# A change to a kernel

A Trainium2 kernel in Tile. Each change is traced through the code before it is run; then its result is given, and at the end why.

## The inputs

From the reference program:

~~~python
D_MODEL = 1024
BATCH = 1
SEQ = 512
DEPTH = 1
DEC_BATCH = 8
DEC_SEQ = 8
PAST_LEN = 1024
PAGE_SIZE = 128
H_RET = 4
DK_RET = D_MODEL // 8
DV_RET = D_MODEL // 8
RET_CHUNK = 128
ROPE_BASE = 10000.0
RET_QK_W = H_RET * DK_RET
RET_V_W = H_RET * DV_RET
ATT_GROUPS = ((128, 1), (512, 4), (2048, 16))
N_GROUPS = 3
H_ATT = 8
DH_ATT = D_MODEL // 16
ATT_SPAN = 128
ATT_QKV_W = N_GROUPS * H_ATT * DH_ATT
ATT_OUT_W = H_ATT * DH_ATT
NEG = -1e30
N_BUCKETS = 32
MAX_DISTANCE = 2048
N_KEYS = 128
N_EXPERTS = N_KEYS * N_KEYS
H_PEER = 8
DK_PEER = 256
TOPK_PEER = 16
PEER_BLOCK = 256
ALPHA = (2 * DEPTH) ** 0.25
BETA = (8 * DEPTH) ** -0.25
LN_EPS = 1e-5
HN_EPS = 1e-6
IN_SPLITS = (RET_QK_W, RET_QK_W, RET_V_W, RET_V_W, ATT_QKV_W, ATT_QKV_W, ATT_QKV_W, D_MODEL, D_MODEL)
IN_COLS = RET_QK_W * 2 + RET_V_W * 2 + ATT_QKV_W * 3 + D_MODEL * 2
kernel_name = "hybrid_retention_dilated_attn_peer_decode_step"
_drawn_inputs = setup_inputs
def setup_inputs(seed: int = 0) -> dict:
    key = jax.random.key(seed)
    ks = jax.random.split(key, 24)
    f32 = jnp.float32
    def nrm(k, shape, s):
        return jax.random.normal(k, shape, f32) * s
    nbuf = [min(w, PAST_LEN) for (w, _) in ATT_GROUPS]
    return {
        "x_prompt": nrm(ks[0], (BATCH, SEQ, D_MODEL), 1.0),
        "x_sample": nrm(ks[1], (DEC_BATCH, DEC_SEQ, D_MODEL), 1.0),
        "state_ret": nrm(ks[2], (DEPTH, DEC_BATCH, H_RET, DK_RET, DV_RET), 0.5),
        "cache_att_w128": nrm(ks[3], (DEPTH, DEC_BATCH, nbuf[0], 2, H_ATT, DH_ATT), 1.0),
        "cache_att_w512": nrm(ks[4], (DEPTH, DEC_BATCH, nbuf[1], 2, H_ATT, DH_ATT), 1.0),
        "cache_att_w2048": nrm(ks[5], (DEPTH, DEC_BATCH, nbuf[2], 2, H_ATT, DH_ATT), 1.0),
        "c_prompt": nrm(ks[6], (BATCH, D_MODEL), 1.0),
        "c_sample": nrm(ks[7], (DEC_BATCH, D_MODEL), 1.0),
        "w_ada": nrm(ks[8], (DEPTH, D_MODEL, 6 * D_MODEL), 0.5 * D_MODEL ** -0.5),
        "b_ada": nrm(ks[9], (DEPTH, 6 * D_MODEL), 0.02),
        "w_in": nrm(ks[10], (DEPTH, D_MODEL, IN_COLS), D_MODEL ** -0.5),
        "w_ret_o": nrm(ks[11], (DEPTH, RET_V_W, D_MODEL), BETA * RET_V_W ** -0.5),
        "w_att_o": nrm(ks[12], (DEPTH, ATT_OUT_W, D_MODEL), BETA * ATT_OUT_W ** -0.5),
        "w_out": nrm(ks[13], (DEPTH, D_MODEL, D_MODEL), BETA * D_MODEL ** -0.5),
        "b_out": nrm(ks[14], (DEPTH, D_MODEL), 0.02),
        "ln1_g": 1.0 + nrm(ks[15], (DEPTH, D_MODEL), 0.02),
        "ln1_b": nrm(ks[16], (DEPTH, D_MODEL), 0.02),
        "peer_wq": nrm(ks[17], (DEPTH, D_MODEL, H_PEER * DK_PEER), D_MODEL ** -0.5),
        "peer_keys": nrm(ks[18], (DEPTH, H_PEER, 2, N_KEYS, DK_PEER // 2), (DK_PEER // 2) ** -0.5),
        "peer_u": nrm(ks[19], (DEPTH, N_EXPERTS, D_MODEL), D_MODEL ** -0.5),
        "peer_v": nrm(ks[20], (DEPTH, N_EXPERTS, D_MODEL), BETA),
        "ln2_g": 1.0 + nrm(ks[21], (DEPTH, D_MODEL), 0.02),
        "ln2_b": nrm(ks[22], (DEPTH, D_MODEL), 0.02),
        "rel_bias": nrm(ks[23], (N_BUCKETS, N_GROUPS * H_ATT), 0.5),
    }
def setup_inputs(seed=0):
    import zlib
    import numpy as np
    out = dict(_drawn_inputs(seed))
    spreads = {}
    factors = {'w_att_o': 3.507, 'b_out': 6.827, 'ln2_g': 2.74, 'ln2_b': 2.828, 'rel_bias': 8.0}
    for name, (base, spread) in spreads.items():
        noise = np.random.default_rng([zlib.crc32(name.encode()), seed]).standard_normal(out[name].shape)
        drawn = base * np.exp(spread * noise) if base else spread * noise
        out[name] = __import__('jax').numpy.asarray(drawn.astype(out[name].dtype))
    for name, factor in factors.items():
        out[name] = (out[name] * factor).astype(out[name].dtype)
    return out
~~~

## The kernel

This version passes the check below. Parts that the changes do not touch are left out, as marked.

~~~python
import math
import numpy as np
import concourse.bass as bass
import concourse.tile as tile
from concourse import mybir
F32 = mybir.dt.float32
F32R = mybir.dt.float32r
BF16 = mybir.dt.bfloat16
I32 = mybir.dt.int32
U32 = mybir.dt.uint32
AF = mybir.ActivationFunctionType
OP = mybir.AluOpType
AX = mybir.AxisListType
D = 1024
NB, TS, L = 8, 8, 512
NS = NB * TS
PAST = 1024
HR, HA, DH, NG = 4, 8, 64, 3
NKEYS = (128, 512, 1024)
DILS = (1, 4, 16)
WINS = (128, 512, 2048)
NEG = -1e30
ALPHA = 2.0 ** 0.25
SEG = (0, 136, 656, 1176)
R1, R2P, R2S, R3P, R3W, R3E = 383, 255, 527, 255, 960, 15
VEC_OFF = ((0,), (R1, R1 + R2P), (R1 + R2P + R2S, R1 + R2P + R2S + R3P, R1 + R2P + R2S + R3P + R3W))
VEC_G = (0, R1, R1 + R2P + R2S, R1 + R2P + R2S + R3P + R3W + R3E)
NVEC = VEC_G[3]
DKS = 128.0 ** -0.5
MINF = -3.0e38
PG = 3
AHEAD = 1
HEAD = 16
ON_ACT = 1
ROWS = 4
RATE = 2.8
KT = 2
SVT = 6
SPT = 1
# ... lines 40 to 45 stand in the diff
EARLY = [[i] for i in range(8)]
QS = "ps"
LGB = 3
# ... lines 49 to 69 left out
    half = 64
# ... lines 71 to 73 left out
def constants():
# ... lines 75 to 78 left out
    for q in range(4):
        r = 32 * q
        e[r, 0] = 1
        for t in range(NS):
# ... lines 83 to 100 left out
    t = np.arange(NS)
# ... lines 102 to 105 left out
    c["c_qdec_s"] = np.broadcast_to(np.tile(qd8, (1, NB))[None], (128, HR, NS))
# ... lines 107 to 142 left out
def prep(inp):
# ... lines 144 to 177 left out
    ks, vs = [], []
    for gi, n in enumerate(("cache_att_w128", "cache_att_w512", "cache_att_w2048")):
# ... lines 180 to 183 left out
        ks.append(c[:, :, 0].transpose(0, 2, 1).reshape(NB, 4, 128, -1).transpose(0, 2, 1, 3))
        vs.append(c[:, :, 1].reshape(NB, -1, 128, 512))
    ks = [np.pad(k, ((0, 0), (0, 0), (0, 0), (0, TS))) for k in ks]
    o["kc"] = np.ascontiguousarray(np.concatenate(ks, 3))
# ... lines 188 to 196 left out
def body(tc, I, O, dbg=None):
    nc = tc.nc
    PE, DVE, ACT, POOL, SP = nc.tensor, nc.vector, nc.scalar, nc.gpsimd, nc.sync
    KQ, VQ = {"p": POOL, "s": SP, "a": ACT}[QS[0]], {"p": POOL, "s": SP, "a": ACT}[QS[1]]
# ... lines 201 to 211 left out
    DR = pool("dram", space=bass.MemoryType.DRAM)
# ... lines 213 to 226 left out
    def const(name, pl=P0, eng=SP):
        a = I[name]
        t = pl.tile(list(a.shape), F32, name="k" + name, tag="k" + name)
# ... lines 230 to 235 left out
    def pair(hi, lo):
        return lambda k, s=slice(None): (hi[k // 4][:, k % 4, s], lo[k // 4][:, k % 4, s])
    c4 = lambda a: a.rearrange("p (c i) -> p c i", c=4)
    def old_rows():
        for b in range(NB):
            for g, n in enumerate((1, 4, 8)):
                rows = NKEYS[g] - TS
                k = rows * 1024 // (16 * n)
                for i in range(n):
                    o = b * NKEYS[g] * 1024 + i * 16 * k
                    yield raw(O[f"ca{g}_s"], o, [[k, 16], [1, k]]), raw(I[f"cache{g}"], o + TS * 1024, [[k, 16], [1, k]])
    old = old_rows()
    def copy_old(n, ins):
        with tc.issue_after(ins):
# ... lines 250 to 254 left out
    def w_raw(pl=W, bufs=RB):
        return pl.tile([128, 1024], F32, name="wraw", tag="wraw", bufs=bufs)
# ... lines 257 to 260 left out
    def split(hi, lo, src):
        ACT.activation(hi, src, AF.Copy)
        return DVE.tensor_tensor(lo, src, fv(hi), op=OP.subtract).ins
    order = []
    def plan(name, c, u, n):
# ... lines 266 to 298 stand in the diff
        plan("w_q_s", c, 0, 4)
    for g in range(NG):
        plan("w_av", g, 0, 4)
        for x in range(8 * g, 8 * g + 8):
            if x not in sum(EARLY, []):
                plan("w_aqk", x // 4, x % 4, 1)
    for z in range(2):
        for u in range(4):
            plan("w_ro_s", u // 2, 2 * (u % 2) + z, 1)
    for name, n in (("w_out", 2), ("w_q", 4)):
        for c in range(n):
            plan(name, c, 0, 4)
    first_x = order.index(("w_ro_s", 0, 0))
# ... lines 312 to 318 stand in the diff
    def load_units():
        while len(raws) < len(order):
            i = len(raws)
            name, c, u = order[i]
            if i < first_x and more and room(True, MORE):
                r, extra = w_raw(more[0], MORE), True
            elif room(False, RB):
                r, extra = w_raw(), False
# ... lines 327 to 333 stand in the diff
                copy_old(CP, ins)
# ... lines 335 to 341 stand in the diff
            parts = w_hi(), w_lo()
            state["split"] = split(*parts, raws[i])
        units.append(tuple(x.rearrange("p (k e) -> p k e", e=e) for x in parts))
    def take(name, c, u, n=2):
        a = state["done"]
        while len(units) < len(order) and sum(not plain(i) for i in range(a, len(units))) < UB:
            load_units()
            if len(units) == len(raws):
                break
            split_unit()
        load_units()
        assert order[a:a + n] == [(name, c, u + i) for i in range(n)] and len(units) >= a + n, (order[a], name, c, u)
        state["done"] += n
        return units[a:a + n]
    def mm3(ps, a, b, first, last):
        PE.matmul(ps, a[0], b[0], start=first, stop=False)
        PE.matmul(ps, a[0], b[1], start=False, stop=False)
        PE.matmul(ps, a[1], b[0], start=False, stop=last)
    def both(w, k, s=slice(None)):
        n = w[0][0].shape[1]
        return tuple(x[:, k % n, s] for x in w[k // n])
# ... lines 363 to 367 left out
    SC = pool("chain", side="right")
    def stacked(name):
        return SC.tile([128, 8, 128], F32R, name=name, tag="stk", bufs=2)
    def stack64(dst, src):
# ... lines 372 to 377 stand in the diff
    SP.dma_start(cst[:, :, 0:9], I["cT"])
    ident = const("c_ident", eng=ACT)
    sel19 = const("c_sel", eng=ACT)
    iota = const("c_iota", eng=ACT)
    ACT.activation(cst[:, :, 0:9], cst[:, :, 0:9], AF.Silu)
    scT = A.tile([128, 8, 65], F32, name="scT")
    shT = A.tile([128, 8, 65], F32, name="shT")
# ... lines 385 to 391 stand in the diff
                PE.matmul(ps[32 * q:32 * q + 32, 0:256], cst[:, 4 * z + q, :], *both(w, 4 * z + q), start=z == 0, stop=z == 1)
        m = pl.tile([106, 256], F32, name="m19", tag="m19", bufs=3)
        o = 512 * c + 256 * half
        SP.dma_start(m[105:106, :], I["b_ada"][:, o:o + 256])
        ACT.activation(m[0:105, :], ps[0:105, 0:256], AF.Copy)
        pt = tr_ps()
        if c < 4:
            for b in range(2):
                PE.matmul(pt[:, 128 * b:128 * b + 65], m[:, 128 * b:128 * b + 128], sel19[:, 0:65], start=True, stop=True)
            v = pt[:, 0:256].rearrange("p (b c) -> p b c", b=2)[:, :, 0:65]
            b = 4 * (c % 2) + 2 * half
            if c < 2:
                DVE.tensor_copy(shT[:, b:b + 2, :], v)
            else:
                DVE.tensor_scalar(scT[:, b:b + 2, :], v, 1.0, None, op0=OP.add)
        else:
            PE.matmul(pt[0:9, 0:256], sel19[:, 65:74], m, start=True, stop=True)
            t = pl.tile([9, 256], F32, name="m9", tag="m9", bufs=1)
            DVE.tensor_copy(t, pt[0:9, 0:256])
            SP.dma_start(modD[:, o - 2048:o - 1792], t)
    hh, hl = wide("xh"), wide("xl")
    h = lambda k, s=slice(None): (hh[:, k, s], hl[:, k, s])
    for q in range(2):
        for c in (2 + q, q):
            for half in range(2):
                ada_half(A, c, half)
            if c >= 2:
                with tc.issue_after(state["load"]):
                    SP.dma_start(xT[:, 4 * q:4 * q + 4], I["xT"][:, 4 * q:4 * q + 4])
        for kb in range(4 * q, 4 * q + 4):
            x = xT[:, kb, NS:]
# ... lines 423 to 432 stand in the diff
    oh = A.tile([33, NVEC], F32, name="oh")
    SP.dma_start(oh, I["c_bucket"])
    for g in range(NG):
# ... lines 436 to 451 left out
    def proj_t(w, m, x, ks=range(8), sel=slice(0, L)):
        ps = mm_ps()[:, 0:sel.stop - sel.start]
        for k in ks:
            mm3(ps, both(w, k, slice(128 * m, 128 * m + 128)), x(k, sel), k == ks[0], k == ks[-1])
        return ps
    def proj_n(w, x, sel):
        ps = mm_ps()[:, 0:256]
        for k in range(8):
            mm3(ps, x(k, sel), both(w, k), k == 0, k == 7)
        return ps
# ... lines 462 to 468 stand in the diff
        ACT.activation(t, ps[64:128, :], AF.Copy)
        if func is None:
            DVE.tensor_tensor(dst, ps[0:64, :], t, op=OP.add)
        else:
            DVE.tensor_tensor(t, ps[0:64, :], t, op=OP.add)
            ACT.activation(dst, t, func)
    def head_norm(pl, o, n, eps=1e-6):
        P = o.shape[0]
        st = pl.tile([128, 4, 6], F32, name="hst", tag="hst", bufs=2)
        mv = pl.tile([128, 4, 2], F32, name="hmv", tag="hmv", bufs=2)
        for c in range(n):
            DVE.bn_stats(st[0:P, c, :], o[:, c, :])
        for c in range(n):
            DVE.bn_aggr(mv[0:P, c, :], st[0:P, c, :])
        rs = pl.tile([128, 4], F32, name="hrs", tag="hrs", bufs=2)
        DVE.tensor_scalar(rs[0:P, 0:n], mv[0:P, 0:n, 1], eps, None, op0=OP.add)
        ACT.activation(rs[0:P, 0:n], rs[0:P, 0:n], AF.Sqrt)
        DVE.reciprocal(rs[0:P, 0:n], rs[0:P, 0:n])
        y = pl.tile([128, 4, 128], F32, name="hny", tag="hny", bufs=1)
        for c in range(n):
            DVE.tensor_scalar(y[0:P, c, :], o[:, c, :], mv[0:P, c, 0:1], rs[0:P, c:c + 1], op0=OP.subtract, op1=OP.mult)
        return y[0:P]
    vnD = DR.tile([NG, NS, 512], F32, name="vnD")
    gD = DR.tile([16, 128, L], F32, name="gD")
    gsD = DR.tile([NS, 2048], F32, name="gsD")
    B = pool("gates", side="right")
    S = pool("satt", side="right")
    qTs = S.tile([128, NG, 4, NS], F32, name="qTs")
    kTs = S.tile([128, NG, 4, NS], F32, name="kTs")
# ... lines 498 to 500 left out
    for i in range(2):
        qz = S.tile([128, NG, 4, 2, 32], F32, name=f"qz{i}")
        POOL.memset(qz, 0.0)
        qzs.append(qz)
    att_s = S.tile([128, 4, NS], F32, name="att_s")
    RS = pool("rets", side="right")
    rope_s, intra_s, qdec_s, kdec_s, bmask = (const(n, RS) for n in ("c_rope_s", "c_intra_s", "c_qdec_s", "c_kdec_s", "c_bmask"))
    rv, rg = slot("x5", F32), slot("x7", F32)
    rvs = RS.tile([64, 512], F32, name="rvs")
    rgs = RS.tile([64, 512], F32, name="rgs")
    tiles = [slice(128 * t, 128 * t + 128) for t in range(4)]
    def vg(c, half):
        p, s, f = ((rv, rvs, AF.Copy), (rg, rgs, AF.Silu))[c]
        w = take("w_rvg", c, 2 * half)
        cs = slice(256 * half, 256 * half + 256)
        proj_s(RS, s[:, cs], hs, w, func=f if c else None)
        for t in range(4):
            ACT.activation(p[:, t, cs], proj_n(w, h, tiles[t]), f)
    def transpose64(dst, src, n):
        pt = tr_ps()
        for m in range(n):
            PE.transpose(pt[:, 64 * m:64 * m + 64], src[:, 128 * m:128 * m + 128], ident[0:64, 0:64])
        ACT.activation(dst, pt[:, 0:64 * n].rearrange("p (m t) -> p m t", m=n), AF.Copy)
# ... lines 524 to 534 stand in the diff
            hf = c % 2
            transpose64((qTs, kTs)[half][:, g, 2 * hf:2 * hf + 2, :], t, 2)
            if half:
                SP.dma_start(new(256 * hf), t)
# ... lines 539 to 557 left out
    qm = bigB[:, 0, :].rearrange("p (a b t) -> p a b t", a=NB, b=NB)
    r1, r2 = (bigB[0:64, i, :].rearrange("p (n m z d) -> p n m z d", n=2, m=2, z=2) for i in (1, 2))
    POOL.memset(qm, 0.0)
# ... lines 561 to 567 stand in the diff
            for z in range(2):
                DVE.tensor_tensor(r1[:, n, :, z], q4[:, n, :, z], rs4[:, 0, n, z, None, :].to_broadcast([64, 2, 64]), op=OP.mult)
                POOL.tensor_tensor(r2[:, n, :, z], q4[:, n, :, 1 - z], rs4[:, 1, n, z, None, :].to_broadcast([64, 2, 64]), op=OP.mult)
        DVE.tensor_tensor(r1, r1, r2, op=OP.add)
        rot = r1.rearrange("p n m z d -> p (n m z d)")
        qkT = RS.tile([128, 4, 64], F32, name="qkT", tag="qkT", bufs=1)
        transpose64(qkT, rot, 4)
        ons = sp_ps()
        for j in range(2):
            hd = 2 * hp + j
# ... lines 578 to 583 left out
            sc = RS.tile([64, 64], F32, name="scs", tag="scs", bufs=2)
            DVE.tensor_tensor(sc, psc[0:64, 0:64], intra_s[:, hd, :], op=OP.mult)
            s0 = RS.tile([128, NB, 128], F32, name="s0", tag="s0", bufs=2)
            with tc.issue_after(state["load"]):
                SP.dma_start(s0, I["state"][hd])
# ... lines 589 to 593 left out
            POOL.tensor_tensor(vb, rvs[:, None, hcol].to_broadcast([64, NB, 128]),
                               bmask[:, :, None].to_broadcast([64, NB, 128]), op=OP.mult)
            kds = RS.tile([64, 128], F32, name="kds", tag="kds", bufs=2)
# ... lines 597 to 603 left out
            copy_old(CS_, SP.dma_start(O["st_s"][0, :, hd].rearrange("b d e -> d b e"), s0).ins)
        y = head_norm(RS, ons[0:64, 0:256].rearrange("p (c e) -> p c e", c=2), 2)
        DVE.tensor_tensor(y[:, 0:2, :], y[:, 0:2, :], rgs[:, 256 * hp:256 * hp + 256].rearrange("p (c e) -> p c e", c=2), op=OP.mult)
# ... lines 607 to 609 left out
        stack64(ras[:, 2 * hp:2 * hp + 2, :], pt[:, 0:128].rearrange("p (j t) -> p j t", j=2))
    for hp in range(2):
        retention_s(hp)
    state["bank"] = mm_ps
    RS.release()
    SV = pool("spv", side="right")
    SEGS = [(0, 0, 0, 136), (0, 1, 136, 512), (1, 1, 512, 656), (1, 2, 656, 1024), (2, 2, 1024, 1176)]
    def sample_qk(bp):
        qz = qzs[bp % 2]
        for b2 in range(2):
            for h2 in range(2):
# ... lines 621 to 623 left out
                POOL.tensor_copy(qz[rows, :, :, b2, c:c + 8], qTs[rows, :, :, TS * b:TS * b + TS])
        banks = [ac_ps() for _ in range(3)]
        for p in range(4):
            kt = []
            for b2 in range(2):
                b = 2 * bp + b2
                k = S.tile([128, SEG[3]], F32, name="kt", tag="kt", bufs=KT)
                KQ.dma_start(k, I["kc"][b, :, p, :])
                new = raw(k, 128, [list(k.ap[0]), [520, 3], [1, 8]])
                POOL.tensor_copy(new, kTs[:, :, p, TS * b:TS * b + TS])
# ... lines 634 to 639 left out
    def sample_pv(bp, banks):
# ... lines 641 to 650 left out
        POOL.tensor_copy(pn.rearrange("p (g t) -> p g t", g=3), raw(lg, 128, [list(lg.ap[0]), [520, 3], [1, 8]]))
# ... lines 652 to 654 left out
        for a in range(0, 9, 4):
# ... lines 656 to 660 left out
            for b2 in range(2):
                ACT.activation(pT[:, b2, a:a + len(sub), :].rearrange("k i (p j) -> k i p j", p=4), v[:, b2, 0:len(sub)], AF.Copy)
# ... lines 663 to 667 left out
        for b2 in range(2):
            SP.dma_start(vn[:, b2], raw(vnD, TS * (2 * bp + b2) * 512, [[NS * 512, NG], [512, TS], [1, 512]]))
        for i in range(-1, 9):
            vs = []
            for b2 in range(2):
                v = vn[:, b2] if i < 0 else SV.tile([128, 512], F32, name="svt", tag="svt", bufs=SVT)
                if i >= 0:
                    VQ.dma_start(v, I["vc"][2 * bp + b2, :, i, :])
                vs.append(v)
            for hf in range(2):
                for b2 in range(2):
                    q = pTn[:, b2] if i < 0 else pT[:, b2, i]
                    o = 64 * b2 + 32 * hf
                    PE.matmul(po[o:o + 32], q[:, 32 * hf:32 * hf + 32], vs[b2][:, 256 * hf:256 * hf + 256], start=i < 0, stop=i == 8)
        om = SV.tile([128, 256], F32, name="som", tag="som", bufs=1)
        DVE.tensor_tensor(om, po, diag, op=OP.mult)
# ... lines 684 to 687 left out
    aqkD = {x: DR.tile([128, L], F32, name=f"aqk{x}") for x in sum(EARLY, [])}
    def gate_rows(c, half):
        w = take("w_gate", c, 2 * half)
        t = B.tile([64, 256], F32, name="gts", tag="gts", bufs=1)
        proj_s(B, t, hs, w, func=AF.Sigmoid)
        o = 512 * c + 256 * half
        SP.dma_start(gsD[:, o:o + 256], t)
        for m in range(2):
            t = B.tile([128, L], F32, name="gt", tag="gt", bufs=2)
            ACT.activation(t, proj_t(w, m, h), AF.Sigmoid)
            SP.dma_start(gD[4 * c + 2 * half + m], t)
        for x in EARLY[2 * c + half]:
            t = B.tile([128, L], F32, name="gt", tag="gt", bufs=2)
            ACT.activation(t, proj_t(take("w_aqk", x // 4, x % 4, 1), 0, h), AF.Copy)
            SP.dma_start(aqkD[x], t)
        for i in range(2 if 2 * c + half < 6 else 0):
            ada_half(B, 4 + 2 * c + half, i)
    for bp in range(4):
        banks = sample_qk(bp)
        gate_rows(bp, 0)
        sample_pv(bp, banks)
        gate_rows(bp, 1)
    stack64(ras[:, 4:8, :], att_s)
    SV.release()
    S.release()
    B.release()
    more.clear()
    def bcast(pl, name, src, off, P=128, tag=None, bufs=1):
# ... lines 716 to 728 stand in the diff
        ACT.activation(z, z, AF.Identity, bias=mv[0:P, 3:4], scale=mv[0:P, 2:3])
    S1 = pool("sample", side="right")
    def s4k(name):
        return S1.tile([64, D], F32, name=name, tag="s4", bufs=5)
    def to_stack(name, src):
# ... lines 734 to 737 left out
        stack64(o, pt.rearrange("p (k t) -> p k t", k=8))
# ... lines 739 to 741 left out
    SP.dma_start(z64, raw(I["b_out"], 0, [[0, NS], [1, D]]))
    POOL.tensor_tensor(z64, z64, gt1s, op=OP.mult)
    xs = s4k("xs")
    SP.dma_start(xs, I["xs"])
    DVE.scalar_tensor_tensor(z64, xs, ALPHA, z64, op0=OP.mult, op1=OP.add)
    mixs = s4k("mixs")
    for c in range(2):
        for half in range(2):
            w = take("w_ro_s", c, 2 * half)
            cs = slice(512 * c + 256 * half, 512 * c + 256 * half + 256)
            rr = s4k("rr")
            gr = rr[:, 0:512].rearrange("p (z c) -> p z c", z=2)
            r = rr[:, 512:1024].rearrange("p (z c) -> p z c", z=2)
            SP.dma_start(gr, gsD.rearrange("t (z c) -> t z c", z=2)[:, :, cs])
            for z2 in range(2):
                proj_s(S1, r[:, z2, :], ras, w, ks=range(4 * z2, 4 * z2 + 4))
            POOL.tensor_tensor(r, r, gr, op=OP.mult)
            POOL.tensor_tensor(mixs[:, cs], r[:, 0, :], r[:, 1, :], op=OP.add)
# ... lines 760 to 766 left out
    def rot_rows(hp, m):
        w = take("w_rqk", hp, m, 1)
        if m % 2 == 0:
            rq[hp, m], rq[hp, m + 1] = two_blocks()
        q = rq[hp, m]
        ps = proj_t(w, 0, h)
        sw = R.tile([128, L], F32, name="sw", tag="sw", bufs=1)
        ACT.activation(sw[0:64, :], ps[64:128, :], AF.Copy)
        ACT.activation(sw[64:128, :], ps[0:64, :], AF.Copy)
        DVE.tensor_tensor(q, ps, rope_t[:, 0, :], op=OP.mult)
        POOL.tensor_tensor(sw, sw, rope_t[:, 1, :], op=OP.mult)
        POOL.tensor_tensor(q, q, sw, op=OP.add)
    def retention(hp):
        for j in range(2):
            hd = 2 * hp + j
            qT, kT = rq[hp, j], rq[hp, 2 + j]
            qd = R.tile([128, 4, 128], F32, name="qd", tag="qd", bufs=1)
            POOL.tensor_tensor(qd, c4(qT), qdec[:, hd:hd + 1, :].to_broadcast([128, 4, 128]), op=OP.mult)
# ... lines 785 to 788 left out
            ACT.activation(kd, c4(pk), AF.Copy, scale=kdec[:, hd:hd + 1])
# ... lines 790 to 804 left out
            copy_old(CR, SP.dma_start(O["st_p"][0, 0, hd], st[:, 3, :]).ins)
# ... lines 806 to 820 left out
        for half in range(2):
# ... lines 822 to 835 left out
    DVE.scalar_tensor_tensor(t, G2, 1.0, t, op0=OP.add, op1=OP.mult)
    DVE.tensor_tensor(x, z64, t, op=OP.mult)
# ... lines 838 to 840 left out
    DVE.scalar_tensor_tensor(t, G2, 1.0, t, op0=OP.add, op1=OP.mult)
    POOL.tensor_tensor(t, t, B2, op=OP.add)
    DVE.tensor_tensor(x, x, t, op=OP.add)
# ... lines 844 to 846 left out
        for half in range(2):
# ... lines 848 to 900 left out
        DVE.tensor_reduce(sm, cv, axis=AX.X, op=OP.add)
# ... lines 902 to 926 left out
        for half in range(2):
# ... lines 928 to 941 left out
    SC.release()
# ... lines 943 to 945 left out
    def consume():
        with tc.issue_after(state["split"]):
# ... lines 948 to 950 left out
    def gather(table, e, j):
        r = S2.tile([128, D], F32, name="row", tag="row", bufs=ROWS)
        POOL.indirect_dma_start(out=r, out_offset=None, in_=I[table], in_offset=bass.IndirectOffsetOnAxis(ap=e[:, j:j + 1], axis=0))
# ... lines 954 to 973 left out
    def advance(n, after, steps=sample_steps):
        consume()
        t = P0.tile([1, 1], F32, name="pace", tag="pace", bufs=2)
        with tc.issue_after(POOL.tensor_copy(t, after[0:1, 0:1]).ins):
            for _ in range(n):
                next(steps, None)
# ... lines 980 to 986 left out
    SP.dma_start(t, I["c_sel8"])
    ACT.activation(sel8r, t, AF.Copy)
    def branch(z, xh, xl, pl, bufs):
        for u in range(4):
            (hi, lo), = take("w_ro_s", u // 2, 2 * (u % 2) + z, 1)
            for m in range(2):
                j = 2 * u + m
                gr = pl.tile([128, L], F32, name="gr", tag="gr", bufs=bufs)
                SP.dma_start(gr, gD[8 * z + j])
                ps = mm_ps()
                cs = slice(128 * m, 128 * m + 128)
                for k in range(4):
                    mm3(ps, (hi[:, k, cs], lo[:, k, cs]), (xh[:, k, :], xl[:, k, :]), k == 0, k == 3)
                yield j, ps, gr
    def cache_rows(g, hf, tile0, natural):
        o = O[f"ca{g}_p"]
        n = natural.shape[1]
        SP.dma_start(raw(o, 256 * hf + tile0 * 128 * 1024, [[1024, 128], [128 * 1024, n], [1, 256]]), natural)
# ... lines 1005 to 1016 left out
    def transpose_p(p, n):
# ... lines 1018 to 1021 left out
        ACT.activation(o[:, :128 * n], pt[:, :128 * n], AF.Copy)
        return o
# ... lines 1024 to 1030 stand in the diff
            for c in range(4):
                SP.dma_start(raw(O[f"ca{g}_p"], 512 + 1024 * c, [[4096, 128], [1, 512]]), v[c])
        for hf in range(2):
            n = 256 if g == 0 else 128
            bias = T.tile([128, 4, 256], F32, name="bias", tag="bias", bufs=2)[:, :, 0:n]
            SP.dma_start(bias, sk_p[g](4 * hf, 4, 128, 127, n))
            qk = []
            for m in range(4):
                q = T.tile([128, L], F32, name="aqk", tag="aqk", bufs=6)
                x = 8 * g + 4 * hf + m
                if x in aqkD:
# ... lines 1042 to 1048 stand in the diff
                mix = lambda k, s=slice(None): (mh[:, k, s], ml[:, k, s])
                for j, ps, gr in branch(0, ret_h, ret_l, T, 2):
                    DVE.tensor_tensor(gr, gr, ps, op=OP.mult)
                    split(*mix(j), gr)
            kt = [3] if g == 0 else [0, 1, 2, 3]
            for a in range(0, len(kt), 2):
# ... lines 1055 to 1060 left out
                ACT.activation(kn[:, 0:len(sub), :], pt[:, :256 * len(sub)].rearrange("p (i d) -> p i d", d=256), AF.Copy)
                cache_rows(g, hf, a, kn[:, 0:len(sub), :])
            for pp in range(2):
                pr = 2 * hf + pp
                po = sp_ps()
                heads = [(h2, slice(64 * h2, 64 * h2 + 64), 2 * pr + h2, 2 * pp + h2) for h2 in range(2)]
                def logits(parts):
                    banks = [ac_ps() for _ in heads]
                    for qs, ks, cs in parts:
                        for h2, rows, _, _ in heads:
                            PE.matmul(banks[h2][:, cs], qk[pp][rows, qs], qk[2 + pp][rows, ks], start=True, stop=True)
# ... lines 1072 to 1074 left out
                pts = [[], []]
                if g == 0:
                    banks = logits([(slice(0, 128), slice(0, 128), slice(0, 128)), (slice(128, 256), slice(0, 256), slice(128, 384))])
                    for (h2, rows, hd, hb), pA in zip(heads, banks):
# ... lines 1079 to 1081 left out
                        pts[h2].append(transpose_p(softmax_bank(lA, g, hd, [(0, 128), (128, 256)], [0, 1]), 3))
                    banks = logits([(slice(256 + 128 * i, 384 + 128 * i), slice(128 + 128 * i, 384 + 128 * i), slice(256 * i, 256 * i + 256)) for i in range(2)])
                    for (h2, rows, hd, hb), pB in zip(heads, banks):
# ... lines 1085 to 1087 left out
                        pts[h2].append(transpose_p(softmax_bank(lB, g, hd, [(0, 256), (256, 256)], [2, 3]), 4))
                    src = [[(0, 0, 0)], [(0, 0, 1), (1, 0, 2)], [(1, 1, 0), (2, 1, 1)], [(2, 1, 2), (3, 1, 3)]]
                else:
                    banks = logits([(slice(r, L, 4), slice(r, L, 4), slice(128 * r, 128 * r + 128)) for r in range(4)])
                    for (h2, rows, hd, hb), pA in zip(heads, banks):
# ... lines 1093 to 1095 left out
                        pts[h2].append(transpose_p(softmax_bank(lA, g, hd, [(128 * r, 128) for r in range(4)], [0, 1, 2, 3]), 4))
                    src = [[(r, 0, r)] for r in range(4)]
                for c in range(4):
                    for i, (vt, x, b) in enumerate(src[c]):
# ... lines 1100 to 1106 stand in the diff
                    ACT.activation(dst, po.rearrange("p (r m) -> p r m", r=4), AF.Copy)
                else:
                    ACT.activation(dst, po, AF.Copy)
    st0 = T.tile([128, 2, 4, 8], F32, name="st0")
    for z, s in enumerate((NM[0], LS[0])):
# ... lines 1112 to 1115 left out
        ACT.activation(t, pt[0:8, :], AF.Copy)
# ... lines 1117 to 1119 left out
        ACT.activation(st0[:, z], pt[:, 0:32].rearrange("p (r h) -> p r h", r=4), AF.Copy)
    nms, lss = [st0[:, 0], NM[1], NM[2]], [st0[:, 1], LS[1], LS[2]]
    mn = T.tile([128, 4, 8], F32, name="mn")
    DVE.tensor_tensor(mn, nms[0], nms[1], op=OP.min)
    DVE.tensor_tensor(mn, mn, nms[2], op=OP.min)
# ... lines 1125 to 1143 left out
    for p in range(4):
        for g in range(NG):
# ... lines 1146 to 1150 left out
            else:
                t = T.tile([128, 512], F32, name="mt", tag="lg", bufs=LGB)
                DVE.tensor_tensor(t, oT[g][:, p, :], pf, op=OP.mult)
                (POOL if g < MP else DVE).tensor_tensor(attT[:, p, :], attT[:, p, :], t, op=OP.add)
    att_h, att_l = slot("x5"), slot("x7")
    for p in range(4):
        split(att_h[:, p, :], att_l[:, p, :], attT[:, p, :])
# ... lines 1158 to 1163 left out
    h2g = S3.tile([128, D], F32, name="h2g")
    e3 = S3.tile([128, 128], I32, name="e3")
    g3 = S3.tile([128, 128], F32, name="g3")
# ... lines 1167 to 1173 stand in the diff
        split(*mix(j), gr)
    gt1, G2, B2 = (bcast(M, n, modD, o) for n, o in (("gt1", 0), ("G2", 2048), ("B2", 1024)))
# ... lines 1176 to 1187 stand in the diff
    POOL.tensor_tensor(B2, B2, l1b, op=OP.add)
    DVE.scalar_tensor_tensor(G2, G2, 1.0, l1g, op0=OP.add, op1=OP.mult)
    h2h, h2l = [slot("x4"), slot("x5")], [slot("x6"), slot("x7")]
    h2p = pair(h2h, h2l)
    ws = {}
    for c, ts in ((0, (0, 1, 2, 3)), (1, (0, 1, 2, 3)), (2, (0,)), (3, (0,)), (2, (1,)), (3, (1,)), (2, (2, 3)), (3, (2, 3))):
        if c not in ws:
            ws[c] = take("w_out", c // 2, 2 * (c % 2))
        w = ws[c]
        cs = slice(256 * c, 256 * c + 256)
        for t in ts:
            z = zs[t]
            ps = proj_n(w, mix, tiles[t])
            tmp = M.tile([128, 256], F32, name="tmp", tag="tmp", bufs=2)
            DVE.tensor_tensor(tmp, ps, gt1[:, cs], op=OP.mult)
# ... lines 1203 to 1209 stand in the diff
            DVE.tensor_tensor(h2, z, G2, op=OP.mult)
            DVE.tensor_tensor(h2, h2, B2, op=OP.add)
            for kq in range(2):
# ... lines 1213 to 1218 left out
    M.release()
# ... lines 1220 to 1223 left out
    def u_part(i):
        u = w_raw().rearrange("p (k e) -> p k e", e=128)
        SP.dma_start(u, I["uT"][i])
        uh = w_hi().rearrange("p (k e) -> p k e", e=128)
        ul = w_lo().rearrange("p (k e) -> p k e", e=128)
        ACT.activation(uh, u, AF.Copy)
        POOL.tensor_tensor(ul, u, fv(uh), op=OP.subtract)
        ps = tr_ps()
# ... lines 1232 to 1237 left out
    def u_ahead(n):
        for _ in range(n):
            i = next(pre, None)
            if i is not None:
                copy_old(CU, SP.dma_start(actD[i], u_part(i)).ins)
# ... lines 1243 to 1246 left out
    for c in range(4):
        keys = C1.tile([128, 4, 128], F32, name="keys", tag="keys", bufs=2)
        SP.dma_start(keys, I["keysT"][:, 4 * c:4 * c + 4, :])
        qT = C1.tile([128, 4, L], F32, name="qT", tag="qT", bufs=2)
        for a in range(2):
            ws = take("w_q", c, 2 * a)
            for hv in (slice(0, 256), slice(256, 512)):
                for i in range(2):
                    ACT.activation(qT[:, 2 * a + i, hv], proj_t(ws[i:i + 1], 0, h2p, sel=hv), AF.Copy)
            advance(GQ, qT[:, 2 * a])
        for t in range(NT):
# ... lines 1258 to 1261 left out
            ACT.activation(s, c4(ps), AF.Copy)
# ... lines 1263 to 1268 left out
    def spread(t):
# ... lines 1270 to 1276 left out
        ACT.activation(tT[:, 0:3, :], pt[:, 0:384].rearrange("p (z t) -> p z t", z=3), AF.Copy)
        ACT.activation(tT[:, 3, :], pt[:, 256:384], AF.Copy, scale=-1.0)
        for b in range(128 // TB):
            stage = XA.tile([128, 128, TB], F32, name="stage", tag=("xh", "xl")[b % 2], bufs=1)
            for q in range(TB // 4):
# ... lines 1282 to 1287 left out
                for j in range(4):
                    col = lambda z: tT[:, z, o + j:o + j + 1]
                    if j < ON_ACT:
                        ACT.activation(oh0[:, j, :], iota, AF.Abs, bias=col(0), scale=-1.0)
# ... lines 1292 to 1309 left out
    M = pool("peer", side="right")
# ... lines 1311 to 1313 left out
        ACT.activation(x, x, AF.Copy, scale=ALPHA)
    def finish(t, y, gt, out):
        P = out.shape[0]
# ... lines 1317 to 1321 left out
        half = [slice(512 * c, 512 * c + 512) for c in range(2)]
        for c, s in enumerate(half):
            DVE.tensor_tensor(z[:, s], y[c], gt[:, s], op=OP.mult)
        DVE.tensor_tensor(z, z, x, op=OP.add)
# ... lines 1326 to 1397 left out
def run_body(nc, arrays, dbg=None):
    ins = {k: nc.dram_tensor(f"in_{k}_dram", a.shape, mybir.dt.from_np(a.dtype), kind="ExternalInput").ap() for k, a in arrays.items()}
# ... lines 1400 to 1412 left out
~~~

## The check

Each version is built for the chip and then run in the instruction-level simulator with its race detector on. The run must end, and the outputs must be finite and agree with the reference within bounds. A version can fail by a data race, a semaphore race, a deadlock, NaN or inf, wrong values, a read of memory that it has not written, or a refusal by the build. The simulator fills memory that was never written with NaN and refuses most reads of bytes that still belong to an earlier tile. Tile gives a tile its slot at its first write; tiles of one tag take their slots in the order in which the code first writes them, while other ready work may be reordered; a deadlock over slots is found when the kernel is built.

## Change 1, to the kernel above

~~~diff
--- before.py
+++ after.py
@@ -40,6 +40,8 @@
 GS = 3
 GQ = 4
 GL = 0
+GRB = 6
+GSL = (3, 3, 3, 3, 3, 3)
 GX = 1
 ON_POOL = (1, 0)
 MP = 2
@@ -266,33 +268,33 @@
         order.extend((name, c, u + i) for i in range(n))
     ROWS_S = []
     for g in range(NG):
-        for name, c in (("w_av", g), ("w_aqk_s", 2 * g), ("w_aqk_s", 2 * g + 1)):
+        for name, c in (("w_av*", g), ("w_aqk_s*", 2 * g), ("w_aqk_s*", 2 * g + 1)):
             ROWS_S += [(name, c, half) for half in range(2)]
     VG = [(c, half) for c in range(2) for half in range(2)]
     VG_AT = (0, 4, 9, 14)
     for c in (2, 0, 3, 1):
-        plan("w_ada", c, 0, 4)
+        plan("w_ada*", c, 0, 4)
     for i, (name, c, half) in enumerate(ROWS_S):
         if i in VG_AT:
             x = VG[VG_AT.index(i)]
             plan("w_rvg", x[0], 2 * x[1], 2)
         plan(name, c, 2 * half, 2)
     for hp in range(2):
-        plan("w_rqk_s", hp, 0, 4)
+        plan("w_rqk_s*", hp, 0, 4)
     for c in range(4):
         for half in range(2):
             plan("w_gate", c, 2 * half, 2)
             for x in EARLY[2 * c + half]:
                 plan("w_aqk", x // 4, x % 4, 1)
             if 2 * c + half < 6:
-                plan("w_ada", 4 + 2 * c + half, 0, 4)
+                plan("w_ada*", 4 + 2 * c + half, 0, 4)
     for c in range(2):
         plan("w_ro_s", c, 0, 4)
     plan("w_rqk", 0, 0, 2)
     for c in range(2):
         plan("w_out", c, 0, 4)
     for c in range(2):
-        plan("w_ada", 10 + c, 0, 4)
+        plan("w_ada*", 10 + c, 0, 4)
     plan("w_rqk", 0, 2, 2)
     plan("w_rqk", 1, 0, 4)
     for c in (0, 2, 1, 3):
@@ -312,7 +314,7 @@
     more, held = [], []
     raws, units, state = [], [], {"done": 0, "bank": ac_ps, "ada": None}
     def plain(i):
-        return order[i][0] == "w_ada"
+        return order[i][0][-1] == "*"
     def room(extra, n):
         ring = [i for i, x in enumerate(held) if x == extra][-n:]
         return len(ring) < n or ring[0] < (state["done"] if plain(ring[0]) else len(units))
@@ -327,7 +329,7 @@
             else:
                 break
             held.append(extra)
-            ins = state["load"] = SP.dma_start(r, I[name][c, u].rearrange("p k e -> p (k e)")).ins
+            ins = state["load"] = SP.dma_start(r, I[name.rstrip("*")][c, u].rearrange("p k e -> p (k e)")).ins
             if 0 <= i - first_x + CP0 < CP1:
                 copy_old(CPN, ins)
             elif i >= len(order) - COPY_FROM:
@@ -335,7 +337,7 @@
             raws.append(r)
     def split_unit():
         i = len(units)
-        e = I[order[i][0]].shape[-1]
+        e = I[order[i][0].rstrip("*")].shape[-1]
         if plain(i):
             parts = (raws[i],)
         else:
@@ -372,6 +374,7 @@
         split(dst[:, :, 0:NS], dst[:, :, NS:128], src)
     hs = stacked("hs")
     ras = stacked("ras")
+    hsp = SC.tile([128, 8, NS], F32, name="hsp")
     A = pool("ada", side="right")
     cst = P0.tile([128, 8, 32], F32, name="cst")
     POOL.memset(cst, 0.0)
@@ -385,7 +388,7 @@
     modD = DR.tile([9, 4096], F32, name="modD")
     xT = A.tile([128, 8, NS + L], F32, name="xT")
     def ada_half(pl, c, half):
-        w = take("w_ada", c, 2 * half)
+        w = take("w_ada*", c, 2 * half)
         ps = sp_ps()
         for z in range(2):
             for q in range(4):
@@ -423,10 +426,9 @@
             DVE.tensor_scalar(x, x, scT[:, kb, 0:1], shT[:, kb, 0:1], op0=OP.mult, op1=OP.add)
             split(*h(kb), x)
         ks = slice(4 * q, 4 * q + 4)
-        x = xT[:, ks, 0:NS]
-        POOL.tensor_tensor(x, x, scT[:, ks, 1:65], op=OP.mult)
-        POOL.tensor_tensor(x, x, shT[:, ks, 1:65], op=OP.add)
-        stack64(hs[:, ks], x)
+        POOL.tensor_tensor(hsp[:, ks], xT[:, ks, 0:NS], scT[:, ks, 1:65], op=OP.mult)
+        POOL.tensor_tensor(hsp[:, ks], hsp[:, ks], shT[:, ks, 1:65], op=OP.add)
+        stack64(hs[:, ks], hsp[:, ks])
     vecD = DR.tile([8, NVEC], F32, name="vecD")
     rel = A.tile([33, 24], F32, name="rel")
     SP.dma_start(rel, I["rel"])
@@ -462,7 +464,12 @@
     def proj_s(pl, dst, x, w, ks=range(8), func=None):
         ps = state["bank"]()[:, 0:256]
         for k in ks:
-            hi, lo = both(w, k)
+            parts = both(w, k)
+            if len(parts) == 1:
+                i = k - ks[0]
+                PE.matmul(ps[64 * (i % 2):64 * (i % 2) + 64], x[:, k, :], *parts, start=i < 2, stop=i >= len(ks) - 2)
+                continue
+            hi, lo = parts
             PE.matmul(ps, x[:, k, :], hi, start=k == ks[0], stop=False)
             PE.matmul(ps, x[:, k, :], lo, start=False, stop=k == ks[-1])
         t = pl.tile([64, 256], F32, name="cmb", tag="cmb", bufs=2)
@@ -524,11 +531,11 @@
     def att_rows(name, c, half):
         w = take(name, c, 2 * half)
         t = RS.tile([64, 256], F32, name="arow", tag="arow", bufs=2)
-        proj_s(RS, t, hs, w)
+        proj_s(RS, t, hsp, w)
         g = c if name == "w_av" else c // 2
         n = NKEYS[g]
         new = lambda o: raw(O[f"ca{g}_s"], (n - TS) * 1024 + o, [[n * 1024, NB], [1024, TS], [1, 256]])
-        if name == "w_av":
+        if name == "w_av*":
             SP.dma_start(vnD[g, :, 256 * half:256 * half + 256], t)
             SP.dma_start(new(512 + 256 * half), t)
         else:
@@ -561,7 +568,7 @@
     def retention_s(hp):
         qks = RS.tile([64, 512], F32, name="qks", tag="qks", bufs=1)
         for half in range(2):
-            proj_s(RS, qks[:, 256 * half:256 * half + 256], hs, take("w_rqk_s", hp, 2 * half))
+            proj_s(RS, qks[:, 256 * half:256 * half + 256], hsp, take("w_rqk_s*", hp, 2 * half))
         q4 = qks.rearrange("p (n m z d) -> p n m z d", n=2, m=2, z=2)
         rs4 = rope_s.rearrange("p i n (z d) -> p i n z d", z=2)
         for n in range(2):
@@ -716,13 +723,13 @@
         t = pl.tile([128, D], F32, name=name, tag=tag or name, bufs=bufs)[0:P]
         SP.dma_start(t, raw(src, 4096 + off, [[4096, NB], [0, TS], [1, D]]) if P == NS else raw(src, off, [[0, P], [1, D]]))
         return t
-    def normalise(pl, z, P):
+    def normalise(pl, z, P, eps=1e-5):
         st = pl.tile([128, 2, 6], F32, name="lst", tag="lst", bufs=2)
         mv = pl.tile([128, 4], F32, name="lmv", tag="lmv", bufs=2)
         for c in range(2):
             DVE.bn_stats(st[0:P, c, :], z[:, 512 * c:512 * c + 512])
         DVE.bn_aggr(mv[0:P, 0:2], st[0:P])
-        DVE.tensor_scalar(mv[0:P, 2:3], mv[0:P, 1:2], 1e-5, None, op0=OP.add)
+        DVE.tensor_scalar(mv[0:P, 2:3], mv[0:P, 1:2], eps, None, op0=OP.add)
         ACT.activation(mv[0:P, 2:3], mv[0:P, 2:3], AF.Sqrt)
         DVE.reciprocal(mv[0:P, 2:3], mv[0:P, 2:3])
         DVE.scalar_tensor_tensor(mv[0:P, 3:4], mv[0:P, 0:1], -1.0, mv[0:P, 2:3], op0=OP.mult, op1=OP.mult)
@@ -1024,7 +1031,7 @@
     for g in range(NG):
         v = v0 if g == 0 else values(g)
         for half in range(2):
-            advance(GS, v[3][:, 256 * half:])
+            advance(GSL[2 * g + half], v[3][:, 256 * half:])
         if g == 0:
             SP.dma_start(raw(O["ca0_p"], 512, [[1024, 128], [1, 512]]), v[3])
         else:
@@ -1042,7 +1049,7 @@
                     SP.dma_start(q, aqkD[x])
                 else:
                     ACT.activation(q, proj_t(take("w_aqk", 2 * g + hf, m, 1), 0, h), AF.Copy)
-                    advance(GS, q)
+                    advance(GSL[2 * g + hf], q)
                 qk.append(q)
             if (g, hf) == (NG - 1, 1):
                 mh, ml = wide("xh"), wide("xl")
@@ -1100,7 +1107,7 @@
                         for h2, rows, hd, _ in heads:
                             PE.matmul(po[rows, 128 * c:128 * c + 128], v[vt][:, 64 * hd:64 * hd + 64], pts[h2][x][:, 128 * b:128 * b + 128],
                                       start=i == 0, stop=i == len(src[c]) - 1)
-                advance(GS * sum(x in aqkD for x in range(8 * g + 4 * hf, 8 * g + 4 * hf + 4)) // 2, pts[1][0])
+                advance(GSL[2 * g + hf] * sum(x in aqkD for x in range(8 * g + 4 * hf, 8 * g + 4 * hf + 4)) // 2, pts[1][0])
                 dst = oT[g][:, pr, :]
                 if g:
                     dst = dst.rearrange("p (m r) -> p r m", r=4)
@@ -1167,7 +1174,7 @@
     M = pool("ln", side="right")
     def m4k(name):
         return M.tile([128, D], F32, name=name, tag="m4", bufs=3)
-    for j, ps, gr in branch(1, att_h, att_l, M, 4):
+    for j, ps, gr in branch(1, att_h, att_l, M, GRB):
         DVE.tensor_tensor(gr, gr, ps, op=OP.mult)
         DVE.tensor_tensor(gr, gr, fv(ml[:, j, :]), op=OP.add)
         POOL.tensor_tensor(gr, gr, fv(mh[:, j, :]), op=OP.add)
@@ -1176,12 +1183,12 @@
     l1b, l1g, gb = m4k("l1b"), m4k("l1g"), m4k("gb")
     for t, n in ((l1b, "ln1_b"), (l1g, "ln1_g"), (gb, "b_out")):
         SP.dma_start(t, raw(I[n], 0, [[0, 128], [1, D]]))
+    ACT.activation(gt1, gt1, AF.Copy, scale=1.0 / ALPHA)
     POOL.tensor_tensor(gb, gb, gt1, op=OP.mult)
     zs = []
     for t in range(NT):
         z = M.tile([128, D], F32, name="z", tag="z", bufs=NT)
         SP.dma_start(z, I["xp"][128 * t:128 * t + 128, :])
-        ACT.activation(z, z, AF.Copy, scale=ALPHA)
         POOL.tensor_tensor(z, z, gb, op=OP.add)
         zs.append(z)
     DVE.scalar_tensor_tensor(l1b, G2, 1.0, l1b, op0=OP.add, op1=OP.mult)
@@ -1203,7 +1210,7 @@
             DVE.tensor_tensor(z[:, cs], z[:, cs], tmp, op=OP.add)
             if c < 3:
                 continue
-            normalise(M, z, 128)
+            normalise(M, z, 128, 1e-5 / ALPHA ** 2)
             advance(GL, z)
             SP.dma_start(xnD[1 + t], z)
             h2 = h2g if t == TD else m4k("h2")
~~~

### Trace

1. The diff, hunk by hunk.
 - Constants `GRB = 6` and `GSL` (six threes).
 - Plan names `w_av`, `w_aqk_s`, `w_ada` and `w_rqk_s` get a trailing `*` in the sample and ada rows. The later prompt entry `plan("w_av", g, 0, 4)` keeps its name.
 - `plain` tests the star. `load_units` and `split_unit` strip it to find the input.
 - New tile `hsp` [128, 8, 64] F32 in `SC`; the modulation writes it instead of `xT` in place.
 - `proj_s` gets a one-part path into PSUM rows 0:64 and 64:128.
 - `att_rows` and `retention_s` pass `hsp`; the `vnD` branch compares with `"w_av*"`.
 - `normalise` takes `eps`; `GSL` replaces `GS` in three calls; the `gr` ring goes from 4 to 6.
 - The `ln` section scales `gt1` by 1/ALPHA and drops the ALPHA scale of `z`.

2. Names at the ring. `take` asserts `order[a:a + n] == [(name, c, u + i) ...]`, so each starred entry needs a starred caller. `ada_half` and `retention_s` have it. `att_rows` does `take(name, c, 2 * half)`, and its caller is among the lines left out; the assertion forces the name to be `"w_av*"` or `"w_aqk_s*"`, as `ROWS_S` holds them. The input lookup strips the star, so `I["w_av"]` is found.

3. Can a plain unit's raw slot be reloaded before its matmuls? `room` lets a plain holder go only when `ring[0] < state["done"]`. `load_units` runs inside `take` before `state["done"] += n`, so a holder below `done` belongs to an earlier take whose matmuls are already emitted. At the first take, `done` is 0 and nothing plain is released; at a middle one with `a = 20`, holders 0 to 19 may go; units 20 and 21 stay. The last starred units, `w_ada*` 11, lie after `first_x` and use the normal ring. Tile then orders the reload after those reads. Starred units planned before `first_x` in the extra ring are all taken before `more.clear()`. This closes.

4. Is the one-part PSUM grouping sound? Weights have 256 columns, so `both` returns one part per k. With k from 0 to 7: i=0 writes rows 0:64 with start, i=1 writes rows 64:128 with start, i=4 adds to 0:64, i=6 stops rows 0:64 and i=7 stops 64:128. The Trainium skill's PSUM page says that a first matmul clears the bits over the bank in only the quadrants it writes; quadrants 0 and 1 are apart from 2 and 3, so i=1 does not erase i=0. Each half sums four k blocks, and `t` plus `ps[0:64, :]` gives all eight. Operands are F32 on both sides: `hsp[:, k, :]` is [128, 64], the raw weight [128, 256]. Output is 1 KiB of a 2 KiB bank.

5. Who writes `hsp`? For q=0, blocks 0:4, and for q=1, blocks 4:8, both by `POOL.tensor_tensor` from `xT[:, ks, 0:NS]`, in SBUF. `stack64` then reads it for `hs`. Both halves exist before `att_rows`. It lives in `SC`, released after its last readers. `hs` remains for `vg` and gates with hi/lo parts. Its growth is 2 KiB per partition; no space total can be formed from the printed lines.

6. Indices in `att_rows`. The branch was renamed: `if name == "w_av*":`. The line above is unchanged context: `g = c if name == "w_av" else c // 2`. Question: what is g for the value rows? The name is now `"w_av*"`, which is not `"w_av"`, so the else arm applies.
 - c=0: g = 0, as wanted.
 - c=1: g = 1 // 2 = 0, where 1 is wanted.
 - c=2: g = 2 // 2 = 1, where 2 is wanted.
 For `w_aqk_s*`, c runs 0 to 5 and c // 2 is right.

7. Consequences. `SP.dma_start(vnD[g, :, ...], t)` writes `vnD[0]` for c=0, overwrites `vnD[0]` with c=1, then writes `vnD[1]` with c=2. Both halves behave so. No printed line writes `vnD[2]`. The same g picks `n` and `O[f"ca{g}_s"]`: `ca0_s` gets group 1's values, `ca1_s` gets group 2's, and the value halves of the last 8 rows per batch of `ca2_s` get nothing. `old_rows` copies only `NKEYS[g] - TS` rows, 1016 of 1024 for g=2, so it does not cover them.

8. Reader of `vnD`. `SP.dma_start(vn[:, b2], raw(vnD, TS * (2 * bp + b2) * 512, [[NS * 512, NG], [512, TS], [1, 512]]))` walks NG = 3 groups with stride 64·512 elements. For bp=0, b2=0 it reads rows 0..7 of group 0, 1 and 2; group 2 starts at element 65536, never stored. For bp=3, b2=1 it reads rows 56..63, likewise. Memory never written holds NaN, so `vn` carries NaN rows into the `i < 0` matmul with `start=True`, and a NaN there reaches `po` whatever the probability weight. `po` goes to `om` by a multiply with `diag`, where zero times NaN is still NaN, then into the sample attention.

9. Does anything else fill that slice? `vnD` is touched by the write in `att_rows` and the read in `sample_pv` in printed lines. The doubled writes to `vnD[0]` and `ca0_s` have the same ranges and Tile orders them by access history, so they give a wrong value rather than a race.

10. The `ln` section. Before: z = ALPHA·x + gt1·(b_out + mix). After: z' = x + (gt1/ALPHA)·(b_out + mix) = z/ALPHA. The variance falls by ALPHA², and eps becomes 1e-5/ALPHA², so the normalised value is equal. `gt1` is scaled before both `gb` and `tmp` use it. This closes.

11. `GSL` holds 3 everywhere, equal to `GS`, with index 2g+half at most 5: no change in pace. `GRB = 6` adds two [128, 512] F32 buffers, 4 KiB, in `M`; the branch yields eight tiles, each used up in its own trip, so six slots cannot lock.

12. Weighing. The stale comparison in `g = c if name == "w_av" else c // 2` is certain on every schedule. It yields wrong values in groups 0 and 1, but the never-written third of `vnD` and the unwritten rows of `ca2_s` turn up as NaN, which comes before a comparison of finite values. The read of unwritten DRAM is the same event seen earlier, and as the simulator marks it by NaN fill, NaN is the likelier report. The forecast is a failure by NaN.

Verdict before the run: it produces NaN or inf (chance of passing: 2 in 100).

### Result

The version produced NaN or inf.

~~~text
NonfiniteError: vnD_356 has 4096 nan elements, 33.33333333333333%
~~~

## Trying a fix

Step 6 found this fault. The message's 4096 NaN elements, 33.33 per cent of `vnD_356`, fit one of its three groups: 64 rows by 512 is 32768 elements in a group, so the message's count is likely per row or partial, while the third is `vnD[2]`.

~~~diff
--- before.py
+++ after.py
@@ -533,5 +533,5 @@
         t = RS.tile([64, 256], F32, name="arow", tag="arow", bufs=2)
         proj_s(RS, t, hsp, w)
-        g = c if name == "w_av" else c // 2
+        g = c if name == "w_av*" else c // 2
         n = NKEYS[g]
         new = lambda o: raw(O[f"ca{g}_s"], (n - TS) * 1024 + o, [[n * 1024, NB], [1024, TS], [1, 256]])
~~~

With the starred name, c = 0, 1, 2 gives g = 0, 1, 2, so all of `vnD` and the value rows of all three `ca{g}_s` outputs are stored once. The plain path keeps one-part weights, and its PSUM halves lie in separate quadrants. Remaining risks are the space for `hsp` and two more `gr` buffers, though the build got through with both, and a late wrong value or race hidden by the NaN. These weigh little. Chance of passing: 88 in 100.

The patched version passed the check.

The patch cures the fault, adds no order and gives up no part of the change. The pass, not repeated on a chip, covers the starred path, `hsp` and the ALPHA edits together and proves none alone. Of "likely per row or partial", "per row" is false and "partial" holds: 4096 is 8 · 512, the group 2 part of one `vn` load of 3 · 8 · 512 = 12288 elements, hence a third. The printed lines show no other stale comparison.

## Why change 1 failed

A slice of DRAM that is read must have been stored for every value of its index; the check fills what nobody wrote with NaN, while the wrong index is the code's own. Before the change the plan's name and the compared name were the same string, so g = c held.

A chip would be harmed too: by the code, group 2's attention reads stale DRAM, `ca0_s` and `ca1_s` receive other groups' values, and the value halves of `ca2_s`'s new rows stay unwritten.

The trace in hindsight. The forecast was right, by the real cause. Step 6 decided it, and steps 7 and 8 carried it to the unwritten third of `vnD`. Step 4 has one false reason: "Weights have 256 columns, so `both` returns one part per k". The count comes from `parts = (raws[i],)` for a plain unit; 256 columns give four k blocks per unit.

The failing run stopped at the load from `vnD`, before the matmul and the multiply with `diag` of step 8. The patched version keeps the two-half PSUM path, `hsp` and the `GRB`, `GSL` and 1/ALPHA edits, and its pass agrees with steps 3, 4, 5, 10 and 11 in what they conclude. Step 2 rested on the left-out caller of `att_rows`, but the printed assertion forces the name.

To carry over. When a change renames a string key, check every comparison with the old key, including a conditional that picks an index, and run that index for each value to see that every slice read later is written.
